# A change to a kernel

A Trainium2 kernel in raw Bass. Each change is traced through the code before it is run; then its result is given, and at the end why.

## The inputs

From the reference program:

~~~python
D_MODEL = 1024
BATCH = 1
SEQ = 256
DEPTH = 2
HEAD_DIM = 64
ROPE_THETA = 500000.0
ROPE_FRAC = 4
EPS = 1e-6
Q_BLOCK = 128
A_WIDTH = D_MODEL // 2
A_GROUPS = 4
A_GDIM = A_WIDTH // A_GROUPS
A_CHUNK = 128
B_HEADS = 8
B_QK_DIM = 32
B_V_DIM = 2 * B_QK_DIM
B_WIDTH = B_HEADS * B_V_DIM
C_WIDTH = D_MODEL // 2
C_KERNEL = 31
D_HEADS = 8
D_KV_GROUPS = 2
D_WIDTH = D_HEADS * HEAD_DIM
CMP_BLOCK = 32
CMP_STRIDE = 16
CMP_HIDDEN = 2 * HEAD_DIM
SLC_BLOCK = 64
SLC_TOPK = 16
WINDOW = 512
MEM_TOKENS = 256
M_HEADS = 4
M_WIDTH = M_HEADS * HEAD_DIM
MIX_WIDTH = A_WIDTH + B_WIDTH + M_WIDTH
EVEN_SPLITS = (A_WIDTH, A_WIDTH, A_WIDTH,
               2 * B_HEADS * B_QK_DIM, 2 * B_HEADS * B_QK_DIM, B_WIDTH, B_WIDTH,
               M_WIDTH, M_WIDTH)
ODD_SPLITS = (C_WIDTH, C_WIDTH, C_WIDTH,
              D_WIDTH, 6 * D_KV_GROUPS * HEAD_DIM, 3 * D_HEADS, D_WIDTH,
              M_WIDTH, M_WIDTH)
EVEN_IN = sum(EVEN_SPLITS)
ODD_IN = sum(ODD_SPLITS)
D_RNN = D_MODEL
def setup_inputs(seed=0):
    out = dict(first_inputs(seed))
    for name, value in second_inputs(seed + 1).items():
        if name != "x":
            out[name + "_2"] = value
    return out
def setup_inputs(seed=0):
    import zlib
    import numpy as np
    out = dict(_drawn_inputs(seed))
    spreads = {}
    factors = {'mem_norm': 7.841,
     'l0_a_vnorm': 4.243,
     'l0_b_qnorm': 2.963,
     'l0_b_knorm': 2.703,
     'l0_b_lk1': 2.986,
     'l0_b_lq2': 8.0,
     'l0_b_subln': 3.196,
     'l0_m_qnorm': 8.0,
     'l0_m_knorm': 8.0,
     'l1_c_conv_b': 3.689,
     'l1_c_norm': 3.106,
     'l1_d_qnorm': 7.143,
     'l1_d_knorm': 7.319,
     'l1_d_cmp_pos_k': 8.0,
     'l1_d_cmp_pos_v': 8.0,
     'l1_m_qnorm': 8.0,
     'l1_m_knorm': 8.0,
     'norm_mix_g_2': 2.896,
     'norm_ffn_g_2': 3.319,
     'lru_ba_2': 8.0,
     'lru_bx_2': 5.959,
     'kv_ada_b_2': 6.417,
     'kv_norm_g_2': 8.0,
     'mla_kv_latent_g_2': 8.0,
     'mla_q_latent_g_2': 8.0,
     'final_g_2': 2.812}
    for name, (base, spread) in spreads.items():
        noise = np.random.default_rng([zlib.crc32(name.encode()), seed]).standard_normal(out[name].shape)
        drawn = base * np.exp(spread * noise) if base else spread * noise
        out[name] = __import__('jax').numpy.asarray(drawn.astype(out[name].dtype))
    for name, factor in factors.items():
        out[name] = (out[name] * factor).astype(out[name].dtype)
    return out
~~~

## The kernel

This version passes the check below. Parts that the changes do not touch are left out, as marked.

~~~python
import math
from contextlib import ExitStack
import numpy as np
import concourse.bass as bass
from concourse import mybir
F32 = mybir.dt.float32
F32R = mybir.dt.float32r
I32 = mybir.dt.int32
U32 = mybir.dt.uint32
ALU = mybir.AluOpType
ACT = mybir.ActivationFunctionType
AX = mybir.AxisListType
P = 128
S = 256
NT = S // P
D = 1024
KD = D // P
# ... lines 18 to 20 left out
B_HEADS, B_DK, B_DV = 8, 32, 64
M_HEADS, HD = 4, 64
D_HEADS, D_GROUPS = 8, 2
A_GROUPS = 4
C_KERNEL, C_BLOCKS = 31, 4
CMP_BLOCK, CMP_STRIDE = 32, 16
N_CMP = (S - CMP_BLOCK) // CMP_STRIDE + 1
MIX = 1280
KMIX = MIX // P
LAM_INIT = 0.8 - 0.6 * math.exp(-0.3)
ROPE_THETA, ROPE_THETA_2 = 500000.0, 10000.0
EVEN_IN, ODD_IN = 4096, 3864
# ... lines 33 to 36 left out
PEER_HEADS, N_KEYS, TOPK = 8, 128, 16
SLOTS = PEER_HEADS * TOPK
TWO_PI = 2.0 * math.pi
EVEN_RANGES = [(0, 1024, "gelu_tanh"), (1024, 1536, "silu"), (1536, 3072, "copy"), (3072, 3584, "silu"),
# ... lines 41 to 62 left out
        self.own, self.counts, self.eng = own, counts, None
    def on(self, eng):
        self.eng = eng
        return self
    def __call__(self, ins, sem=None, wait=True):
        sem = self.own if sem is None else sem
# ... lines 69 to 74 left out
def build(nc, I, out, upto=99):
    ctx = ExitStack()
    counts = {}
    lasting = lambda name: ctx.enter_context(nc.semaphore(name))
    of_stage, cleared = [], []
    def sem(name):
        of_stage.append(nc.alloc_semaphore(name))
        return of_stage[-1]
# ... lines 83 to 97 left out
    at = [BASE]
# ... lines 99 to 107 left out
    GM = place("gain_mod", [P, 5, KD])
    ident = place("ident", [P, P])
# ... lines 110 to 116 left out
    at[0] = AUX
# ... lines 118 to 120 left out
    HT = place("h_t", [P, KD, S])
# ... lines 122 to 124 left out
    PANELS = at[0]
# ... lines 126 to 130 left out
    def C(name, i=0, n=1):
        return COLS[:, col[name] + i:col[name] + i + n]
    SLOT = KMIX * 512 * 4
    WORK = max(PANELS + 2 * SLOT, RINGS + 53248)
    WORK_END = WORK + N_KEYS * S * 4
    assert WORK_END <= TOP, (WORK_END, TOP)
    slots = [nc.alloc_sbuf_tensor_at(f"panel{i}", [P, SLOT // 4], F32, offset=o)
             for i, o in enumerate((PANELS, PANELS + SLOT, WORK_END - SLOT))]
# ... lines 139 to 150 left out
    zone = Zone()
    bank_pair = nc.alloc_psum_tensor("bank_pair", [P, 2, 512], F32)
    banks = [bank_pair[:, i, :] for i in range(2)] + [nc.alloc_psum_tensor(f"bank{i}", [P, 512], F32) for i in range(2, 8)]
# ... lines 154 to 156 left out
    acc_ready = lasting("acc_ready")
# ... lines 158 to 174 left out
    ODD_PANELS = ((0, 512), (512, 512), (1536, 512), (2048, 512), (2560, 512), (3352, 512), (3072, 280), (1024, 512))
# ... lines 176 to 220 left out
    def wait_panel(pe, i):
        pe.wait_ge(loaded[i % 3], dma_value[i])
    owners = []
    def acc_bank(g):
        return banks[g % 4]
    def wait_acc_free(pe, g):
        if g >= 4:
            o = owners[g - 4]
            pe.wait_ge(acc_free[o], owners[:g - 3].count(o))
# ... lines 230 to 240 left out
        for _ in range(n):
# ... lines 242 to 256 left out
        def load(self, sp, steps):
            while self.loads < min((self.steps_planned + steps) // 2 + 3, self.total // 2):
                q = self.loads
                if q >= 3:
                    sp.wait_ge(mod_used, q - 2)
                sp.dma_start(mod_ring[:, q % 3, :], mod_tiles[q]).then_inc(mod_loaded[q % 3], 16)
                self.loads += 1
            self.steps_planned += steps
        def add(self, f, dve, steps):
            for _ in range(min(steps, self.total - self.steps)):
                q = self.steps // 2
                if self.steps % 2:
                    dve.wait_ge(mod_loaded[q % 3], 16 * (q // 3) + 16)
                    w = mod_ring[:, q % 3, :]
                    f(nc.vector.scalar_tensor_tensor(w, w, 1.0, CROW[:, :], ALU.mult, ALU.mult,
                                                     accum_out=MOD[:, q:q + 1]), mod_used)
                self.steps += 1
    modulation = Modulation()
    def project(name, lhs, evac, owner, K=KD, width=None, chunks=None, ahead=3, mod_steps=0,
                beside=None, norm_next=False):
        if not stage():
            return
        ps = pn[name]
# ... lines 280 to 285 left out
        owners.extend(owner(i, t) for i, _, _, _, t in todo)
        m0 = modulation.steps
        plan = mod_steps if type(mod_steps) is list else [mod_steps] * len(todo)
        before = lambda j: m0 + sum(plan[:max(j, 0)])
# ... lines 290 to 324 left out
    def project_split(name, src, evac, owner, K=KD, parts=None, mod_steps=0, norm_next=False):
# ... lines 326 to 329 left out
        ps = pn[name]
# ... lines 331 to 335 left out
        src_high, src_low, w_high, w_low, used = (
            sem(f"split{n}_{x}") for x in ("src_high", "src_low", "w_high", "w_low", "used"))
# ... lines 338 to 416 left out
        zone.at = mark
    def project_rows(name, rows, order, evac, normed_at, gains=None, gated=False, ready=None, at_act=None, at_dve=None,
# ... lines 419 to 424 left out
        ps = pn[name]
# ... lines 426 to 436 left out
        turned, src_high, src_low, w_high, w_low, used = (
            sem(f"rows{n}_{x}") for x in ("turned", "src_high", "src_low", "w_high", "w_low", "used"))
# ... lines 439 to 462 left out
        with StageBlock() as block:
# ... lines 464 to 470 left out
            def _(pe):
                def turn(m):
                    if m - 4 >= plain:
                        pe.wait_ge(src_low, m - 3 - plain)
                    elif m >= 4:
                        pe.wait_ge(src_high, m - 3)
                    if m in ready:
                        pe.wait_ge(*ready[m])
                    for t in range(NT):
                        last = nc.tensor.transpose(banks[4 + m % 4][:, t * P:(t + 1) * P], rows(order[m], t), ident[:, :])
                    last.then_inc(turned, 1)
                for m in range(3):
                    turn(m)
                for q, (i, m) in enumerate(slices):
# ... lines 485 to 494 left out
                    else:
# ... lines 496 to 501 left out
                        high, low = ring[:, n % 4, 0, :], ring[:, n % 4, 1, :]
# ... lines 503 to 574 left out
        zone.at = mark
        return xn
    def project_t(name, w_of, groups, ks, rhs, evac, owner, ahead=3, mod_steps=0):
        if not stage():
            return
        ps = pn[name]
# ... lines 581 to 622 left out
    def inverse_root(f, v, y, t, mean_done, root_done, eng, done=None):
# ... lines 624 to 641 left out
    def turned_rows(xn, jobs):
        n = Stage.count
        tr_done, turned_act, turned_dve = (sem(f"norm{n}_{x}") for x in ("transposed", "turned_act", "turned_dve"))
        def on_act(act):
            for k in range(1, KD, 2):
                act.wait_ge(tr_done, k + 1)
                got = banks[4 + k % 4][:, 0:S]
                for d, mult, add in jobs:
                    if add is None:
                        ins = nc.scalar.activation(d[:, k, :], got, ACT.Copy, scale=mult[:, k:k + 1])
                    else:
                        ins = nc.scalar.activation(d[:, k, :], got, ACT.Identity, scale=mult[:, k:k + 1], bias=add[:, k:k + 1])
                    ins.then_inc(turned_act, 1)
        def on_dve(dve):
            for k in range(0, KD, 2):
                dve.wait_ge(tr_done, k + 1)
                got = banks[4 + k % 4][:, 0:S]
                for d, mult, add in jobs:
                    if add is None:
                        ins = nc.vector.tensor_scalar(d[:, k, :], got, mult[:, k:k + 1], None, ALU.mult)
                    else:
                        ins = nc.vector.tensor_scalar(d[:, k, :], got, mult[:, k:k + 1], add[:, k:k + 1], ALU.mult, ALU.add)
                    ins.then_inc(turned_dve, 1)
        def there(eng, k):
            eng.wait_ge(turned_act if k % 2 else turned_dve, len(jobs) * (k // 2 + 1))
        def turn(pe, k):
            if k >= 4:
                there(pe, k - 4)
            for t in range(NT):
                last = nc.tensor.transpose(banks[4 + k % 4][:, t * P:(t + 1) * P], xn[:, t, k * P:(k + 1) * P], ident[:, :])
            last.then_inc(tr_done, 1)
        def ahead(pe, k):
            if k == 0:
                for m in range(3):
                    turn(pe, m)
            there(pe, k)
        def behind(pe, k):
            if k + 3 < KD:
                turn(pe, k + 3)
        return on_act, on_dve, there, ahead, behind
# ... lines 682 to 739 left out
        at, c = [], 0
        for src, _, _, _ in todo:
# ... lines 742 to 791 left out
    def ropes(f, eng, todo, half, tmp):
        before = None
        room = tmp.shape[1] // 2
        used = [0, 0]
# ... lines 796 to 817 left out
    def attention(steps, score_banks=(0, 1, 6, 7), beside=None):
# ... lines 819 to 838 left out
        with StageBlock() as block:
            @block.tensor
            def _(pe):
                for s in range(N + VALUE):
# ... lines 843 to 866 left out
                    if s >= VALUE:
# ... lines 868 to 871 left out
                        for x in range(rows(w)):
                            tiles = w["nk"][x] // P
# ... lines 874 to 916 left out
                    f(nc.vector.tensor_tensor_reduce(out, got, mask, scale=-w["scale"], scalar=3.0e38, op0=ALU.add, op1=ALU.min,
                                                     accum_out=neg_max[:, u % 16:u % 16 + 1]), maxed, wait=False)
# ... lines 919 to 966 left out
        zone.at = mark
# ... lines 968 to 1024 left out
    def first_block():
# ... lines 1026 to 1030 left out
        ps = pn["mkv"]
# ... lines 1032 to 1035 left out
        src_high, src_low, w_high, w_low, used = (sem(f"first_{x}") for x in ("src_high", "src_low", "w_high", "w_low", "used"))
# ... lines 1037 to 1048 left out
        with StageBlock() as block:
# ... lines 1050 to 1067 left out
            def _(pe):
                def turn(who, lo, hi):
                    _, _, done, _, _ = jobs[who]
                    if lo == 0:
                        pe.wait_ge(ident_ready, 1)
                        pe.wait_ge(done["normed_dve"], 1)
                        pe.wait_ge(done["normed_act"], 1)
                    for k in range(lo, hi):
                        if k >= 4:
                            pe.wait_ge(done["copied_act" if k % 2 else "copied_dve"], k // 2 - 1)
                        elif who == "x":
                            pe.wait_ge(of_mem["copied_act" if k % 2 else "copied_dve"], KD // 2)
                        for t in range(NT):
                            last = nc.tensor.transpose(banks[4 + k % 4][:, t * P:(t + 1) * P], xn[:, t, k * P:(k + 1) * P],
                                                       ident[:, :])
                        last.then_inc(done["turned"], 1)
                turn("mem", 0, 4)
                for q in range(2 * KD):
# ... lines 1086 to 1089 left out
                    high, low = ring[:, q % 4, 0, :], ring[:, q % 4, 1, :]
# ... lines 1091 to 1106 left out
            def _(act):
# ... lines 1108 to 1119 left out
                def scale(who):
# ... lines 1121 to 1168 left out
            def _(dve):
# ... lines 1170 to 1180 left out
                def scale(who):
# ... lines 1182 to 1244 left out
    def ranges_evac(dst, ranges, width):
        def evac(f, who, i, t, bank, free):
            c0 = i * 512
            n = min(512, width - c0)
            parts = [(max(a, c0), min(b, c0 + n), fn) for a, b, fn in ranges if max(a, c0) < min(b, c0 + n)]
            for j, (a, b, fn) in enumerate(parts):
                last = j == len(parts) - 1
                if who == "v":
                    ins = nc.vector.tensor_copy(dst[:, t, a:b], bank[:, a - c0:b - c0])
                else:
                    ins = nc.scalar.activation(dst[:, t, a:b], bank[:, a - c0:b - c0], FUNCS[fn])
                f(ins, free if last else None, wait=False)
# ... lines 1257 to 1271 left out
    def add_to_x(gate=None):
        def evac(f, who, i, t, bank, free, x_done=None):
            xs = X[:, t, i * 512:(i + 1) * 512]
            if gate is None:
                f(nc.vector.tensor_tensor(xs, bank[:, :], xs, ALU.add), free)
            else:
                tmp = gate[1][:, 0:512]
                f(nc.vector.tensor_tensor(tmp, bank[:, :], gate[0][:, i * 512:(i + 1) * 512], ALU.mult), free)
                f(nc.vector.tensor_tensor(xs, tmp, xs, ALU.add), x_done)
        return evac
    MIX_ORDER = (0, 1, 2, 3, 8, 9, 4, 5, 6, 7)
    zone.at = behind_rows
# ... lines 1284 to 1301 left out
    MQT = lambda h, t: P0[:, t, 2048 + h * P:2048 + (h + 1) * P]
# ... lines 1303 to 1307 left out
    def even_input():
# ... lines 1309 to 1311 left out
        ps = pn["even_in"]
# ... lines 1313 to 1316 left out
        src_high, src_low, w_high, w_low, used = (sem(f"even_{x}") for x in ("src_high", "src_low", "w_high", "w_low", "used"))
# ... lines 1318 to 1344 left out
        def wait_used(eng, q):
# ... lines 1346 to 1348 left out
            else:
                eng.wait_ge(used, i * (KD - 1) + k + 1)
        at = {}
        def dve_work(f, dve):
# ... lines 1353 to 1380 left out
            f(v.tensor_tensor(lam[:, 2:3], lam[:, 1:2], lam[:, 0:1], ALU.subtract), wait=False)
# ... lines 1382 to 1385 left out
            for b, batch in enumerate(batches):
# ... lines 1387 to 1425 left out
                if b == 0:
                    for e in batch:
# ... lines 1428 to 1437 left out
                        f(v.tensor_tensor(x1, tmp[0], tmp[1], ALU.subtract), normed[0], wait=False)
# ... lines 1439 to 1453 left out
        with StageBlock() as block:
# ... lines 1455 to 1462 left out
            def _(dve):
# ... lines 1464 to 1467 left out
                for q, (i, k) in enumerate(slices):
                    if i == 0:
                        dve.wait_ge(src_high, k + 1)
                        nc.vector.tensor_tensor(HTL[:, k, :], HT[:, k, :], HTH[:, k, :].bitcast(F32), ALU.subtract)\
                            .then_inc(src_low, 1)
# ... lines 1473 to 1476 left out
                    if q:
                        dve.wait_ge(w_high, q)
                        w = slots[ps[i] % 3][:, k * 512:(k + 1) * 512]
                        nc.vector.tensor_tensor(ring[:, q % 4, 1, :], w, ring[:, q % 4, 0, :].bitcast(F32), ALU.subtract)\
                            .then_inc(w_low, 1)
# ... lines 1482 to 1506 left out
            def _(pe):
                def turn(name):
                    if name == "normed2":
                        pe.wait_ge(mem_normed, 1)
                        for l in range(2):
                            for b in range(2):
                                for t in range(NT):
                                    c = (2 * b + t) * P
                                    last = nc.tensor.transpose(banks[4 + l][:, c:c + P],
                                                               P0[:, t, MEM_K + 256 * l + b * P:MEM_K + 256 * l + (b + 1) * P],
                                                               ident[:, :])
                            last.then_inc(mem_turned, 1)
                    if name == "normed0":
                        pe.wait_ge(mem_copied, 2)
                        pe.wait_ge(normed[0], 4 * NT)
                        for i, a in enumerate((1536, 2048)):
                            for t in range(NT):
                                for b in range(4):
                                    last = nc.tensor.transpose(banks[4 + 2 * i + t][:, b * P:(b + 1) * P],
                                                               P0[:, t, a + b * P:a + (b + 1) * P], ident[:, :])
                                last.then_inc(qk_turned, 1)
                    if name == "normed1":
                        pe.wait_ge(normed[1], 2 * NT)
                        pe.wait_ge(qk_copied, 2)
                        for t in range(NT):
                            for b in range(2):
                                last = nc.tensor.transpose(banks[4][:, (2 * t + b) * P:(2 * t + b + 1) * P],
                                                           P0[:, t, 3584 + b * P:3584 + (b + 1) * P], ident[:, :])
                        last.then_inc(mq_turned, 1)
                        pe.wait_ge(masked, 1)
                        pe.wait_ge(qk_copied, 4)
                        for t in range(NT):
                            for g in range(A_GROUPS):
                                last = nc.tensor.matmul(banks[5 + t][:, g * P:(g + 1) * P], wst[:, g, :],
                                                        P0[:, t, 512 + g * P:512 + (g + 1) * P], start=True, stop=True)
                            last.then_inc(z_done, 1)
                for q, (i, k) in enumerate(slices):
# ... lines 1544 to 1548 left out
                    if q == 0:
# ... lines 1550 to 1553 left out
                        last.then_inc(used, 1)
                        continue
                    if i == 0:
                        pe.wait_ge(src_low, k + 1)
                    pe.wait_ge(w_low, q)
                    high, low = ring[:, q % 4, 0, :], ring[:, q % 4, 1, :]
                    for t in range(NT):
# ... lines 1561 to 1564 left out
                        if k == KD - 1:
                            last.then_inc(acc_ready, 1)
                    if k < KD - 1:
                        last.then_inc(used, 1)
# ... lines 1569 to 1571 left out
            def _(act):
                f = act_f.on(act)
                evac = ranges_evac(P0, EVEN_RANGES, EVEN_IN)
                def evacuate(i):
                    for t in range(NT):
                        act.wait_ge(acc_ready, g0 + 2 * i + t + 1)
# ... lines 1578 to 1593 left out
                def copy_mem():
                    for l in range(2):
                        act.wait_ge(mem_turned, l + 1)
                        nc.scalar.activation(MKT[:, l, :, :].rearrange("p b s -> p (b s)"), banks[4 + l][:, :], ACT.Copy,
                                             scale=C("mem_k_gain", l)).then_inc(mem_copied, 1)
# ... lines 1599 to 1623 left out
                for q, (i, k) in enumerate(slices):
# ... lines 1625 to 1639 left out
                    if i == 0:
                        nc.scalar.activation(HTH[:, k, :], HT[:, k, :], ACT.Copy).then_inc(src_high, 1)
# ... lines 1642 to 1645 left out
                    if q:
                        w = slots[ps[i] % 3][:, k * 512:(k + 1) * 512]
                        nc.scalar.activation(ring[:, q % 4, 0, :], w, ACT.Copy).then_inc(w_high, 1)
# ... lines 1649 to 1677 left out
        zone.at = mark
    even_input()
    steps = []
    for h in range(B_HEADS):
        for t in range(NT):
            nk = (t + 1) * P
            steps.append(dict(qT=[QT[:, 2 * h + m, t * P:(t + 1) * P] for m in range(2)],
                              kT=[KT((2 * h + m) // 4, t + 1) for m in range(2)], nk=[nk, nk],
                              v=[[P0[:, k, 2560 + h * B_DV:2560 + (h + 1) * B_DV] for k in range(t + 1)]] * 2,
                              scale=B_DK ** -0.5, mask=causal[:, S - nk:S], lam=lam[:, 2:3], coef=None,
# ... lines 1688 to 1719 left out
        zone.at = subln_end
# ... lines 1721 to 1724 left out
    odd_rows = even_output()
    zone.at = keep_first
# ... lines 1727 to 1729 left out
    odd_mix_end = zone.at
# ... lines 1731 to 1743 left out
    def conv_tile(name, shape):
        nonlocal conv_room
        t = nc.alloc_sbuf_tensor_at(name, shape, F32, offset=conv_room)
# ... lines 1747 to 1749 left out
    CT = conv_tile("conv_in_t", [P, C_BLOCKS, PAD + S])
    CY = conv_tile("conv_out_t", [P, C_BLOCKS, S])
# ... lines 1752 to 1757 stand in the diff
    HID = zone("cmp_hidden", [P, 2, D_GROUPS, N_CMP])
    HIDV = zone("cmp_hidden_heads", [P, D_HEADS, CMP_STRIDE])
# ... lines 1760 to 1763 left out
    PC = zone("cmp_probs", [P, NT, D_HEADS, CMP_STRIDE])
# ... lines 1765 to 1777 stand in the diff
            return
        ps, pc = pn["odd_in"], pn["cmp"][0]
        gc = first_group[pc]
        owners.extend("a" * 2 * (len(ps) + 1))
        group = lambda j: first_group[ps[j // 2]] + j % 2
        evacuated = lambda j: owners[:group(j) + 1].count("a")
        hidden_done = owners[:gc + 2].count("a")
        (cleared_d, glu_done, glu_turned, conv_in, raw_doubled, raw_turned, raw_copied, operand_ready, hid_spread, k_cmp_done,
         k_cmp_copied, v_cmp_done, v_cmp_stored, q_turned, q_copied, k_turned, k_copied, m_turned, k_cmp_turned, conv_done,
         conv_turned) = (
            sem(f"odd_{x}") for x in (
                "cleared", "glu_done", "glu_turned", "conv_in", "raw_doubled", "raw_turned", "raw_copied", "operand_ready",
                "hidden_spread", "k_cmp_done", "k_cmp_copied", "v_cmp_done", "v_cmp_stored", "q_turned", "q_copied", "k_turned",
# ... lines 1791 to 1797 stand in the diff
        COLS0, COLS1, M_COL, C_COL = slice(0, 24), slice(24, 34), 24, 32
        with StageBlock() as block:
# ... lines 1800 to 1807 stand in the diff
            def _(pe):
                def beside(j):
                    if j == 4:
                        for t in range(NT):
                            pe.wait_ge(glu_done, 1)
                            for b in range(C_BLOCKS):
                                last = nc.tensor.transpose(banks[6 + t][:, b * P:(b + 1) * P], P1[:, t, b * P:(b + 1) * P],
                                                           ident[:, :])
                            last.then_inc(glu_turned, 1)
                    if j == 8:
                        pe.wait_ge(raw_doubled, 2 * NT)
                        for i in range(2):
                            for g in range(D_GROUPS):
                                for t in range(NT):
                                    c = (2 * g + t) * P
                                    last = nc.tensor.transpose(banks[4 + i][:, c:c + P],
                                                               RAW2[:, t, i, g].rearrange("p a d -> p (a d)"), ident[:, :])
                            last.then_inc(raw_turned, 1)
                    if j == 11:
# ... lines 1827 to 1829 left out
                        for i in range(2):
# ... lines 1831 to 1835 left out
                            last.then_inc(acc_ready, 1)
# ... lines 1837 to 1860 left out
                    if j == 15:
                        pe.wait_ge(normed[1], 3)
                        pe.wait_ge(v_cmp_stored, 1)
                        for t in range(NT):
                            for b in range(2):
                                c = (2 * b + t) * P
                                last = nc.tensor.transpose(banks[5][:, c:c + P], P1[:, t, M_Q + b * P:M_Q + (b + 1) * P],
                                                           ident[:, :])
                        last.then_inc(m_turned, 1)
                        pe.wait_ge(k_copied, 1)
                        nc.tensor.transpose(banks[4][:, 0:N_CMP], KC[:, :, :].rearrange("p g d -> p (g d)"),
                                            ident[0:N_CMP, 0:N_CMP]).then_inc(k_cmp_turned, 1)
                        pe.wait_ge(conv_done, 1)
                        pe.wait_ge(q_copied, NT)
                        for t in range(NT):
                            for b in range(C_BLOCKS):
# ... lines 1877 to 1896 stand in the diff
            def _(act):
                f = act_f.on(act)
                def evac(*js):
                    for j in js:
                        n0, n = ODD_PANELS[j // 2]
                        t, bank = j % 2, acc_bank(group(j))
                        act.wait_ge(acc_ready, group(j) + 1)
                        parts = [(max(a, n0), min(b, n0 + n), fn) for a, b, fn in ODD_RANGES if max(a, n0) < min(b, n0 + n)]
                        for a, b, fn in parts:
                            last = nc.scalar.activation(P1[:, t, a:b], bank[:, a - n0:b - n0], FUNCS[fn])
                            if b == n0 + n:
                                last.then_inc(acc_free["a"], 1)
# ... lines 1909 to 1912 left out
                    nc.scalar.activation(room[:, o:o + 2 * w].rearrange("p (t w) -> p t w", t=NT), flat(a, w), ACT.Square)\
                        .then_inc(squared[b], 1)
# ... lines 1915 to 1928 stand in the diff
                for t in range(NT):
                    for i in range(2):
# ... lines 1931 to 1934 left out
                evac(8)
# ... lines 1936 to 1939 left out
                evac(9)
                squares(0, K_WIN, P, 1280, 9)
                evac(10)
                root(0, COLS0)
                evac(11)
                squares(1, M_Q, 256, 0, 11)
                for i in range(2):
                    act.wait_ge(acc_ready, gc + i + 1)
# ... lines 1948 to 1953 left out
                evac(12)
# ... lines 1955 to 1958 left out
                nc.scalar.activation(room[0:N_CMP, 512:512 + P], KC[:, :, :].rearrange("p g d -> p (g d)"), ACT.Square)\
                    .then_inc(squared[1], 1)
# ... lines 1961 to 1966 stand in the diff
                        r = slice(HD * j, HD * j + HD)
                        last = nc.scalar.activation(DQT[r, j::2, t * P:(t + 1) * P],
# ... lines 1969 to 1972 left out
                evac(15)
                act.wait_ge(m_turned, 1)
                for j in range(2):
                    r = slice(HD * j, HD * j + HD)
                    nc.scalar.activation(MQT[r, j::2, :], banks[5][r, :].rearrange("p (b s) -> p b s", b=2), ACT.Copy)
# ... lines 1978 to 1980 left out
            def _(dve):
# ... lines 1982 to 1985 left out
                def conv(lo, hi):
                    for k in range(lo, hi):
                        ready()
                        for b in range(C_BLOCKS):
                            w = C("l1_c_conv_w", C_BLOCKS * k + b)
                            if k == 0:
                                ins = v.tensor_scalar(CY[:, b, :], CT[:, b, 0:S], w, C("l1_c_conv_b", b), ALU.mult, ALU.add)
# ... lines 1993 to 2004 left out
                    ready()
                    f(v.tensor_tensor(y, y, u, ALU.mult), wait=False)
# ... lines 2007 to 2018 stand in the diff
                    for odd in range(2):
                        r = slice(HD * odd, HD * odd + HD)
                        steps = RT[r, i, :, :].rearrange("p g (m j) -> p j g m", j=CMP_STRIDE)
                        for late in range(2):
                            ks = slice(late * CMP_K // 2, (late + 1) * CMP_K // 2)
                            f(v.tensor_tensor(OP[r, i, ks, :, :], steps[:, odd::2, :, late:late + N_CMP],
                                              POST[r, i, ks].unsqueeze(2).unsqueeze(3)
# ... lines 2026 to 2031 stand in the diff
                    f(v.tensor_reduce(ss[:, 0, c:c + G], room[:, o:o + 2 * w].rearrange("p (g d) -> p g d", d=HD), AX.X, ALU.add),
# ... lines 2033 to 2060 left out
                for x1, x2, tmp in turns:
                    f(v.tensor_tensor(x1, tmp[0], tmp[1], ALU.subtract), normed[0], wait=False)
# ... lines 2063 to 2091 left out
                f(v.tensor_tensor(x1, tmp[0], tmp[1], ALU.subtract), normed[1], wait=False)
# ... lines 2093 to 2098 left out
            def _(pool):
                f = pool_f.on(pool)
                f(nc.gpsimd.memset(CT[:, :, 0:PAD], 0.0))
                f(nc.gpsimd.memset(ss[:, 0, COLS1], 1.0))
# ... lines 2103 to 2115 stand in the diff
    for h in range(D_HEADS):
        g = h // (D_HEADS // D_GROUPS)
        for j, v0 in enumerate((2432, 2688)):
            steps.append(dict(qT=[dq(h)[:, t * P:(t + 1) * P] for t in range(NT)], kT=[KDT[:, j, 0:(t + 1) * P] for t in range(NT)],
                              v=[[P1[:, k, v0 + g * HD:v0 + (g + 1) * HD] for k in range(t + 1)] for t in range(NT)],
                              nk=[(t + 1) * P for t in range(NT)], scale=HD ** -0.5,
# ... lines 2122 to 2149 left out
    def cmp_att_act(f, act, i):
        if i == 1:
            for t in range(NT):
                act.wait_ge(cmp_shifted, t + 1)
                f(nc.scalar.activation(PC[:, t, :, 0:N_CMP], PC[:, t, :, 0:N_CMP], ACT.Exp), cmp_exped, wait=False)
# ... lines 2155 to 2199 left out
    def gain_work(jobs, a, b):
        def work(f):
            f(nc.vector.tensor_tensor(MOD[:, a:b], MOD[:, a:b], C("ada_b_2", a, b - a), ALU.add))
            for i, scale, gain in jobs:
                f(nc.vector.scalar_tensor_tensor(GM[:, i, :], scale, 1.0, gain, ALU.add, ALU.mult), wait=False)
# ... lines 2205 to 2238 left out
        zone.at = odd_mix_end
# ... lines 2240 to 2245 left out
    zone.at = WORK
# ... lines 2247 to 2274 left out
        zone.at = mark
# ... lines 2276 to 2290 left out
    def lru_block():
# ... lines 2292 to 2297 left out
        at = {job: g0 + n for n, job in enumerate(order)}
# ... lines 2299 to 2310 left out
        turned_act, turned_dve, _, turn_ahead, turn_behind = turned_rows(lru_rows, [(HT, GM[:, 0, :], sh1)])
        with StageBlock() as block:
# ... lines 2313 to 2329 left out
            def _(pe):
                def wide_group(g, w, cols):
# ... lines 2332 to 2341 left out
                    last.then_inc(acc_ready, 1)
                for job in order:
# ... lines 2344 to 2349 left out
                    else:
# ... lines 2351 to 2359 left out
                        last.then_inc(acc_ready, 1)
# ... lines 2361 to 2366 left out
                for n, half in enumerate(halves):
                    for i in range(2):
                        w = slots[outs[i] % 3][:, 0:KD * 512].rearrange("p (k n) -> p k n", k=KD)
                        for t in range(NT):
# ... lines 2371 to 2378 left out
                            if n:
                                last.then_inc(acc_ready, 1)
                keep_streaming(banks[7], 8)
            @block.scalar
            def _(act):
# ... lines 2384 to 2386 left out
                def gelu(n):
                    g = at[("gel", n)]
                    act.wait_ge(acc_ready, g + 1)
                    freed(nc.scalar.activation(GT[:, 2 * n:2 * n + 2, :].rearrange("p a b -> p (a b)"), acc_bank(g)[:, :], ACT.Gelu))
                def sigmoids(n):
                    for kind, dst, name in (("r", R, "lru_ba_2"), ("i", IG, "lru_bx_2")):
                        g = at[(kind, n)]
                        act.wait_ge(acc_ready, g + 1)
# ... lines 2395 to 2403 left out
                def root(n):
                    act.wait_ge(m_ready, n + 1)
                    nc.scalar.activation(TH[:, halves[n], :], TH[:, halves[n], :], ACT.Sqrt, scale=-1.0).then_inc(root_ready, 1)
# ... lines 2407 to 2409 left out
                for n in range(4):
                    g = at[("rec", n)]
                    act.wait_ge(acc_ready, g + 1)
# ... lines 2413 to 2532 left out
    def peer(l, q_name, rows_in, jobs_in, gate_cols, normed_at=None, gains=None):
        zone.at = WORK
        zone.limit = WORK_END - SLOT
# ... lines 2536 to 2565 left out
        if stage():
# ... lines 2567 to 2570 left out
            scored, sc_ready, keys_done, decode_in, decoded, exp_in, exp_out, high = (
# ... lines 2572 to 2575 left out
            turned_act, turned_dve, turned_there, turn_ahead, turn_behind = turned_rows(rows_in, jobs_in)
# ... lines 2577 to 2982 left out
        if stage():
# ... lines 2984 to 2986 left out
            ut_high, ut_low, acted, summed, gelued, w_full, w_high, weighted, applied = (
# ... lines 2988 to 3032 left out
            with StageBlock() as block:
# ... lines 3034 to 3082 left out
                def _(pe):
# ... lines 3084 to 3093 left out
                    def apply(b, k, final, opens=False):
                        pe.wait_ge(v_low, b + 1)
                        pe.wait_ge(weighted, b + 1)
                        high, low = weights_at(b)
# ... lines 3098 to 3205 left out
                def _(dve):
# ... lines 3207 to 3225 left out
                    def weigh(b, s):
# ... lines 3227 to 3231 left out
                        high, low = weights_at(b)
# ... lines 3233 to 3289 left out
        zone.at = WORK
        return XN
    zone.at = WORK
    HKV = zone("h_kv_t", [P, KD, S])
    latent_start = zone.at
    next_sh1, next_sc1, _, _, next_sc2, _ = mods(48)
    def latent_gains(f):
        f(nc.vector.tensor_tensor(MOD[:, 48:112], MOD[:, 48:112], C("ada_b_2", 48, 64), ALU.add))
        for i, scale, gain in ((2, next_sc1, C("norm_mix_g_2", 8, 8)), (3, next_sc2, C("norm_ffn_g_2", 8, 8)),
                               (4, MOD[:, 104:112], C("kv_norm_g_2", 0, 8))):
# ... lines 3300 to 3303 left out
    zone.at = latent_start
# ... lines 3305 to 3329 left out
    def latent_input():
# ... lines 3331 to 3341 left out
        turned_act, turned_dve, _, turn_ahead, turn_behind = turned_rows(
# ... lines 3343 to 3566 left out
        zone.at = WORK
# ... lines 3568 to 3608 left out
    tiles = (len(rows) + P - 1) // P
# ... lines 3610 to 3646 left out
~~~

## The check

Each version is built for the chip and then run in the instruction-level simulator with its race detector on. The run must end, and the outputs must be finite and agree with the reference within bounds. A version can fail by a data race, a semaphore race, a deadlock, NaN or inf, wrong values, a read of memory that it has not written, or a refusal by the build. The simulator fills memory that was never written with NaN and refuses most reads of bytes that still belong to an earlier tile. The race detector takes semaphore waits and drains, with what follows from them, as order. Queue order serves between TensorE's matmuls and transposes, except in the row-tile case below; on another engine it does not order a compute instruction's write after an earlier compute instruction's read, whatever the distance. It also counts as data races, when nothing orders them, two engines on one PSUM bank and 32-partition quadrant, reads included; two matmuls from different row tiles of one tiling mode into one bank and quadrant; and two Pool instructions in which different Q7 cores both read or both write the same 16 partitions, the cores being counted from each operand's start partition. A wait on an engine's compute instruction covers its earlier compute instructions. Most reads of SBUF or PSUM bytes last written under another tensor's name are refused, padding included.

## Change 1, to the kernel above

~~~diff
--- before.py
+++ after.py
@@ -1752,6 +1752,8 @@
     CN = conv_tile("conv_out", [P, NT, 512])
     cgain = conv_tile("c_norm", [P, 512])
     load_early.append((cgain[:, :], bcast(I["l1_c_norm"])))
+    SRC_HIGH = nc.alloc_sbuf_tensor_at("odd_src_high", [P, KD, S], F32R, offset=zone.at)
+    SRC_LOW = nc.alloc_sbuf_tensor_at("odd_src_low", [P, KD, S], F32R, offset=odd_mix_end - NT * MIX * 4)
     DQT = zone("d_q_t", [P, D_HEADS, S])
     KDT = zone("d_k_t", [P, 2, S])
     MQT = zone("m_q_t", [P, M_HEADS, S])
@@ -1765,13 +1767,18 @@
     PCT = zone("cmp_probs_t", [P, NT, P])
     cst = zone("cmp_stats", [P, 2, NT, D_HEADS])
     cmp_mark = zone.at
+    HIGH_RING = [nc.alloc_sbuf_tensor_at(f"odd_w_high{i}", [P, 512], F32R, offset=zone.at + i * 2048) for i in range(2)]
     RT = zone("cmp_raw_t", [P, 2, D_GROUPS, S])
     OPN = D_GROUPS * N_CMP
     OPS = zone("cmp_operand", [P, 2 * CMP_K * OPN + P - OPN])
     OP = OPS[:, 0:2 * CMP_K * OPN].rearrange("p (i k g n) -> p i k g n", i=2, k=CMP_K, g=D_GROUPS)
+    HIGH_RING += [nc.alloc_sbuf_tensor_at(f"odd_w_high{i + 2}", [P, 512], F32R, offset=zone.at + i * 2048) for i in range(2)]
     RAW2 = zone("cmp_raw_twice", [P, NT, 2, D_GROUPS, 2, HD])
     room = zone("square_room", [P, 1536])
     K_SLC, K_WIN, M_Q = 2304, 2560, 3352
+    SPLIT = 3
+    LOW_SLOTS = [nc.alloc_sbuf_tensor_at(f"odd_w_low{i}", [P, SLOT // 4], F32R, offset=o)
+                 for i, o in enumerate((PANELS, PANELS + SLOT, WORK_END - SLOT))]
     dq = lambda h: DQT[:, 2 * (h % 4) + h // 4, :]
     def odd_input():
         if not stage():
@@ -1791,7 +1798,19 @@
                 "k_copied", "m_turned", "k_cmp_turned", "conv_done", "conv_turned"))
         squared, mean_done, root_done, normed = (
             [sem(f"odd_{x}{b}") for b in range(2)] for x in ("squared", "means", "roots", "normed"))
-        turned_act, turned_dve, _, turn_ahead, turn_behind = turned_rows(odd_rows, [(HT, C("l1_norm", 0, 8), None)])
+        rows_turned, plain_act, plain_dve, src_high, src_low, w_high, w_low, used = (
+            sem(f"odd_{x}") for x in ("rows_turned", "src_plain_act", "src_plain_dve", "src_high", "src_low", "w_high", "w_low",
+                                      "w_used"))
+        norm_gain = lambda k: C("l1_norm", k)
+        turned_bank = lambda k: banks[4 + k % 4][:, 0:S]
+        slice_in = lambda tiles, i, k: tiles[ps[i] % 3][:, k * 512:(k + 1) * 512]
+        high_of = lambda i, k: HIGH_RING[(i * KD + k) % 4][:, :]
+        def wait_high_used(eng, q):
+            i, k = divmod(q, KD)
+            if k == KD - 1:
+                eng.wait_ge(acc_ready, group(2 * i + 1) + 1)
+            else:
+                eng.wait_ge(used, i * (KD - 1) + k + 1)
         flat = lambda a, w: P1[:, :, a:a + w]
         heads = lambda a, w: P1[:, :, a:a + w].rearrange("p t (g d) -> p t g d", d=HD)
         rows_of = [(1536, 512, dg[:, 0, :], 0, 0), (K_SLC, P, dg[:, 1, :], 1024, 16), (K_WIN, P, dg[:, 1, :], 1280, 20)]
@@ -1800,8 +1819,9 @@
             @block.sync
             def _(sp):
                 issue_early(sp)
-                modulation.load(sp, 28)
+                tiles_ahead = {ps[0]: 6, ps[1]: 8, ps[3]: 4, ps[4]: 10}
                 for p in range(ps[0], ps[-1] + 1):
+                    modulation.load(sp, tiles_ahead.get(p, 0))
                     load_panels(sp, p + 3)
             v0 = small[0]
             @block.tensor
@@ -1877,20 +1897,48 @@
                                 last = nc.tensor.transpose(banks[6 + t][:, b * P:(b + 1) * P], CY[:, b, t * P:(t + 1) * P],
                                                            ident[:, :])
                             last.then_inc(conv_turned, 1)
-                for i, p in enumerate(ps):
-                    n = ODD_PANELS[i][1]
+                def turn(k):
+                    if k >= 4:
+                        pe.wait_ge(src_low, k - 3)
+                        pe.wait_ge(plain_act if k % 2 else plain_dve, (k - 4) // 2 + 1)
+                    for t in range(NT):
+                        last = nc.tensor.transpose(banks[4 + k % 4][:, t * P:(t + 1) * P], odd_rows[:, t, k * P:(k + 1) * P],
+                                                   ident[:, :])
+                    last.then_inc(rows_turned, 1)
+                for k in range(3):
+                    turn(k)
+                for i in range(SPLIT):
+                    wait_acc_free(pe, group(2 * i))
+                    wait_acc_free(pe, group(2 * i + 1))
+                    for k in range(KD):
+                        if i == 0:
+                            pe.wait_ge(src_low, k + 1)
+                        pe.wait_ge(w_low, i * KD + k + 1)
+                        high, low = high_of(i, k), slice_in(LOW_SLOTS, i, k)
+                        for t in range(NT):
+                            for x, (lhs, w) in enumerate(((SRC_HIGH, high), (SRC_HIGH, low), (SRC_LOW, high))):
+                                last = nc.tensor.matmul(acc_bank(group(2 * i + t))[:, :], lhs[:, k, t * P:(t + 1) * P], w,
+                                                        start=(k == 0 and x == 0), stop=(k == KD - 1 and x == 2))
+                            if k == KD - 1:
+                                last.then_inc(acc_ready, 1)
+                        if k < KD - 1:
+                            last.then_inc(used, 1)
+                        if i == 0 and k + 3 < KD:
+                            turn(k + 3)
+                        if i == 2 and k == 2:
+                            beside(4)
+                pe.wait_ge(plain_act, KD // 2)
+                pe.wait_ge(plain_dve, KD // 2)
+                for i in range(SPLIT, len(ps)):
+                    p, n = ps[i], ODD_PANELS[i][1]
                     w = slots[p % 3][:, 0:KD * n].rearrange("p (k n) -> p k n", k=KD)
                     wait_panel(pe, p)
                     for t in range(NT):
                         j = 2 * i + t
                         wait_acc_free(pe, group(j))
                         for k in range(KD):
-                            if j == 0:
-                                turn_ahead(pe, k)
                             last = nc.tensor.matmul(acc_bank(group(j))[:, 0:n], HT[:, k, t * P:(t + 1) * P], w[:, k, :],
                                                     start=(k == 0), stop=(k == KD - 1))
-                            if j == 0:
-                                turn_behind(pe, k)
                         last.then_inc(acc_ready, 1)
                         beside(j)
             @block.scalar
@@ -1915,14 +1963,33 @@
                 def root(b, cols):
                     act.wait_ge(mean_done[b], 1)
                     nc.scalar.activation(ss[:, 1, cols], ss[:, 0, cols], ACT.Sqrt).then_inc(root_done[b], 1)
-                turned_act(act)
-                evac(0, 1, 2, 3, 4)
+                def round_w(i, lo, hi):
+                    for k in range(lo, hi):
+                        q = i * KD + k
+                        if k == 0:
+                            wait_panel(act, ps[i])
+                        if q >= 4:
+                            wait_high_used(act, q - 4)
+                        nc.scalar.activation(high_of(i, k), slice_in(slots, i, k), ACT.Copy).then_inc(w_high, 1)
+                for k in range(KD):
+                    act.wait_ge(rows_turned, k + 1)
+                    nc.scalar.activation(SRC_HIGH[:, k, :], turned_bank(k), ACT.Copy, scale=norm_gain(k)).then_inc(src_high, 1)
+                    if k % 2:
+                        nc.scalar.activation(HT[:, k, :], turned_bank(k), ACT.Copy, scale=norm_gain(k)).then_inc(plain_act, 1)
+                    round_w(0, k, k + 1)
+                round_w(1, 0, 4)
+                evac(0, 1)
+                round_w(1, 4, KD)
+                round_w(2, 0, 4)
+                evac(2, 3)
+                round_w(2, 4, KD - 1)
                 act.wait_ge(cleared_d, 1)
                 for t in range(NT):
                     act.wait_ge(glu_turned, t + 1)
                     nc.scalar.activation(CT[:, :, PAD + t * P:PAD + (t + 1) * P],
                                          banks[6 + t][:, :].rearrange("p (b c) -> p b c", b=C_BLOCKS), ACT.Copy).then_inc(conv_in, 1)
-                evac(5)
+                round_w(2, KD - 1, KD)
+                evac(4, 5)
                 squares(0, 1536, 512, 0, 5)
                 evac(6, 7)
                 act.wait_ge(acc_free["a"], evacuated(7))
@@ -1961,6 +2028,7 @@
                 evac(13)
                 root(1, COLS1)
                 evac(14)
+                act.wait_ge(cleared_d, 2)
                 for t in range(NT):
                     act.wait_ge(q_turned, t + 1)
                     for j in range(2):
@@ -2007,12 +2075,39 @@
                 def means(cols, n, done):
                     ready()
                     f(v.tensor_scalar(ss[:, 0, cols], ss[:, 0, cols], 1.0 / n, EPS, ALU.mult, ALU.add), done, wait=False)
-                turned_dve(dve)
-                modulation.add(f, dve, 28)
+                def lower_w(i, k):
+                    if k == 0:
+                        wait_panel(dve, ps[i])
+                    dve.wait_ge(w_high, i * KD + k + 1)
+                    v.tensor_tensor(slice_in(LOW_SLOTS, i, k), slice_in(slots, i, k), high_of(i, k).bitcast(F32), ALU.subtract)\
+                        .then_inc(w_low, 1)
+                for k in range(KD):
+                    dve.wait_ge(src_high, k + 1)
+                    if k % 2 == 0:
+                        v.scalar_tensor_tensor(SRC_LOW[:, k, :], turned_bank(k), norm_gain(k), SRC_HIGH[:, k, :].bitcast(F32),
+                                               ALU.mult, ALU.subtract).then_inc(src_low, 1)
+                        v.tensor_scalar(HT[:, k, :], turned_bank(k), norm_gain(k), None, ALU.mult).then_inc(plain_dve, 1)
+                    else:
+                        dve.wait_ge(plain_act, k // 2 + 1)
+                        v.tensor_tensor(SRC_LOW[:, k, :], HT[:, k, :], SRC_HIGH[:, k, :].bitcast(F32), ALU.subtract)                            .then_inc(src_low, 1)
+                    lower_w(0, k)
+                    if k in (3, 6):
+                        modulation.add(f, dve, 2)
+                for k in range(KD):
+                    lower_w(1, k)
+                    if k < 5:
+                        modulation.add(f, dve, 2)
+                for k in range(4):
+                    lower_w(2, k)
                 dve.wait_ge(acc_free["a"], evacuated(3))
                 v.tensor_tensor(flat(0, 512), flat(0, 512), flat(512, 512), ALU.mult).then_inc(glu_done, 1)
+                for k in range(4, KD):
+                    lower_w(2, k)
+                    if k == 5:
+                        modulation.add(f, dve, 2)
                 dve.wait_ge(conv_in, NT)
                 conv(0, 14)
+                modulation.add(f, dve, 8)
                 for i in range(2):
                     dve.wait_ge(raw_copied, i + 1)
                     dve.wait_ge(small_loaded, v0)
@@ -2026,6 +2121,7 @@
                                               .broadcast_to([HD, CMP_K // 2, D_GROUPS, N_CMP]), ALU.add),
                               operand_ready, wait=False)
                 conv(14, 17)
+                modulation.add(f, dve, 4)
                 dve.wait_ge(squared[0], 3)
                 for a, w, _, o, c in rows_of:
                     G = 2 * w // HD
@@ -2103,13 +2199,15 @@
                 f(nc.gpsimd.memset(HIDV[:, :, :], 0.0))
                 f(nc.gpsimd.memset(KCT[:, :], 0.0))
                 f(nc.gpsimd.memset(OPS[:, 2 * CMP_K * OPN:], 0.0))
-                for T in (DQT[:, :, :], MQT[:, :, :], PC[:, :, :, :]):
+                for T in (MQT[:, :, :], PC[:, :, :, :]):
                     f(nc.gpsimd.memset(T, 0.0))
                 f(nc.gpsimd.memset(own_rows[:, :], 1.0))
                 f(nc.gpsimd.affine_select(out=own_rows[:, :], in_=own_rows[:, :], compare_op=ALU.is_ge, fill=0.0, base=0,
                                           pattern=[[-CMP_STRIDE, D_HEADS]], channel_multiplier=1))
                 f(nc.gpsimd.affine_select(out=own_rows[:, :], in_=own_rows[:, :], compare_op=ALU.is_ge, fill=0.0,
                                           base=CMP_STRIDE - 1, pattern=[[CMP_STRIDE, D_HEADS]], channel_multiplier=-1), cleared_d)
+                pool.wait_ge(acc_ready, group(2 * SPLIT - 1) + 1)
+                f(nc.gpsimd.memset(DQT[:, :, :], 0.0), cleared_d)
     odd_input()
     zone.at = cmp_mark
     steps = memory_steps(1, lambda h, t: MQT[:, h, t * P:(t + 1) * P], mix[:, :, 1024:1280])
~~~

### Trace

1. Hunks in order.
   - SRC_HIGH (F32R, KD*S*4 = 8192 B) goes at the zone cursor before DQT. SRC_LOW (8192 B) goes at `odd_mix_end - NT * MIX * 4`.
   - HIGH_RING gets two 2048 B tiles at RT's start and two after OPS. LOW_SLOTS rename the three panel slots as F32R, and SPLIT = 3.
   - Eight semaphores replace the three of `turned_rows`; `wait_high_used` is new.
   - SP: 28 modulation steps are spread as 6, 8, 4, 10.
   - PE: panels 0 to 2 become three F32R products per slice. Turns use banks 4 to 7, accumulators banks 0 to 3, and `beside(4)` moves to i=2, k=2.
   - ACT: new rounding and source loops, and a wait for `cleared_d` 2.
   - DVE: new low parts and spread modulation.
   - Pool: DQT's memset moves behind `acc_ready`.

2. Does SRC_HIGH collide with DQT? DQT is 8*256*4 = 8192 B, so the two have the same size. Pool waits `acc_ready, group(2 * SPLIT - 1) + 1`, which is the last split matmul. PE waited for `src_low`, and DVE waited for `src_high` before that, so all SRC_HIGH accesses come earlier. ACT's DQT writes come after `act.wait_ge(cleared_d, 2)`. Only Pool increments `cleared_d`, first on the affine_select and then on the memset, so each value has one source.

3. Is each ring tile free for later owners? RT is 2*2*256*4 = 4096 B, and two ring tiles are 4096 B. RAW2 is 2*2*2*2*64*4 = 4096 B, again two tiles. If the zone aligns RAW2 upward, the upper tiles start in the gap after OPS and still clear the OPS tail that Pool clears. ACT passes `evac(4, 5)`, hence group(5)'s `acc_ready`, before its later raw-copy steps. The lines of those copies are left out. `beside(8)` is later still, and new names are written before PE reads them.

4. Are the PSUM banks of the turns shared by two engines at once?
   - k=0: ACT reads bank 4 for SRC_HIGH, and DVE waits `src_high` 1 before reading bank 4 twice. ACT does not return to that bank for even k.
   - k=1: ACT reads bank 5 twice. DVE waits `plain_act` 1 and reads HT from SBUF, not the bank.
   - `turn(4)` waits `src_low` 1 and `plain_dve` 1; `turn(5)` waits `src_low` 2 and `plain_act` 1; `turn(7)` waits `src_low` 4 and `plain_act` 2.
   - Each covers every reader of the earlier contents, reads against reads included, which the Trainium skill's PSUM page counts as a collision.

5. `beside(4)` writes banks 6 and 7, last read for k=6 and k=7. Is that ordered? PE has waited `w_low` 19, a DVE instruction later than DVE's HT write of k=6 and its wait for `plain_act` 4. ACT's read of bank 7 is therefore covered, as is DVE's of bank 6. `glu_done` is later still.

6. High ring by numbers. For q=4 ACT waits q=0, `used` 1. For q=7, in place of `used`, the reuse at q=11 waits `acc_ready` group(1)+1. For q=12 the value is 1*7+0+1 = 8, which is i=1, k=0's increment. For q=23 it waits for q=19, 2*7+3+1 = 18. The PE's use also follows DVE's read through `w_low`, so the overwrite is ordered against both readers.

7. Low slots: DVE waits `wait_panel` and `w_high`, so ACT's read of the slice is complete. It then reads the panel name and writes the same bytes, element for element, under the low name. PE reads only the low name for panels 0 to 2, all of width 512, so `k * 512` matches the slot layout. The next load's wait inside `load_panels` is left out. The split loop gives the same two `acc_ready` increments per panel as before, after the last read of the slot.

8. Can the new order deadlock around `beside(4)`?
   - It needs `glu_done`, which follows `lower_w(2,3)` (`w_high` 20) and `evacuated(3)`.
   - ACT gives `round_w(2,0..3)`, needing q=12..15 used, all in i=1, then `evac(2, 3)`, needing group(3) complete. None of it needs i=2.
   - `round_w(2,4..6)` needs q=16..18. The increment for q=18 is issued before `beside(4)`, as `used` stands above it.
   - ACT then copies the turns, and `round_w(2,7)` needs q=19. PE reaches that after `beside(4)`, with `w_low` 20 already there. DVE's 21 to 24 follow. No cycle.

9. Accumulators: i=2 waits for the owners four groups earlier, groups of j=0 and 1. ACT's `evac(0, 1)` precedes `round_w(1,4)`, so those are free. `round_w(1,0..3)` before it needs only i=0. Each t has its own bank, with start at k=0, x=0 and stop at k=7, x=2.

10. Modulation count on DVE: 2*2 + 5*2 + 2 + 8 + 4 = 28, equal to 6+8+4+10. With three tiles ahead, the load at ps[0] needs three tiles used. Two come in i=0 and one after `lower_w(1,0)`, whose panel was loaded before this stage. At ps[1] seven are needed, reached at `lower_w(1,4)`, still panel 1. At ps[3] nine are needed. Eight come by `lower_w(2,5)`, and the ninth is in the add of 8 after conv, with its tile loaded already. At ps[4] fourteen are needed. These follow `raw_copied`, from `beside(8)` on panel 4, which was loaded at ps[1]. Could SP hold back a needed panel? Panel 5 is requested at ps[2], before that wait, so the loop closes.

11. Is HT complete when read? PE waits `plain_act` 4 and `plain_dve` 4 before i=3; the even and odd slices are four each. The removed `turn_ahead` waits are replaced by these.

12. Operand legality: `scalar_tensor_tensor` has one PSUM tensor, one SBUF tensor and a [P,1] pointer. F32R outputs of ACT Copy and DVE subtract occur in the printed `even_input`, and the matmul operands are all F32R. Value: high plus low restores the fp32 source and weight; only low*low is dropped. `low` for even k is turned*gain minus high, matching ACT's scale.

13. Places that remain unseen: where `odd_rows` lies, what sits below `odd_mix_end`, and `conv_room`. `odd_rows` is read until `turn(7)` while SRC_LOW and HIGH_RING are written. The size subtracted is that of one [P, NT, MIX] mix, and SRC_LOW's 8192 B fits its 10240 B. No printed line shows an overlap, nor a write of mix in this stage.

14. No fault is met in the printed lines. The riskiest access is SRC_LOW and the ring beside `odd_rows`, whose placement is left out. Among the visible ones it is the memset over SRC_HIGH, closed by `pool.wait_ge(acc_ready, group(2 * SPLIT - 1) + 1)`. The forecast is a pass.

Verdict before the run: it passes the check (chance of passing: 75 in 100).

### Result

The version passed the check. It also gave the right result on a Trainium2 chip.

## Why change 1 passed

A near version failed with a data race:

~~~text
PsumBankConflict: PSUM bank conflict (core 0): Activation READ(bank4) and the earlier DVE READ(bank4) both use PSUM bank 4, partitions 0-31, and nothing orders them: the earlier instruction is DVE instruction #418 and engine Activation is only synchronized with DVE instructions through #417.
[cut]
~~~

From that version to this one:

~~~diff
--- before.py
+++ after.py
@@ -1975,7 +1975,7 @@
                     act.wait_ge(rows_turned, k + 1)
                     nc.scalar.activation(SRC_HIGH[:, k, :], turned_bank(k), ACT.Copy, scale=norm_gain(k)).then_inc(src_high, 1)
-                    round_w(0, k, k + 1)
                     if k % 2:
                         nc.scalar.activation(HT[:, k, :], turned_bank(k), ACT.Copy, scale=norm_gain(k)).then_inc(plain_act, 1)
+                    round_w(0, k, k + 1)
                 round_w(1, 0, 4)
                 evac(0, 1)
@@ -2083,10 +2083,12 @@
                         .then_inc(w_low, 1)
                 for k in range(KD):
+                    dve.wait_ge(src_high, k + 1)
                     if k % 2 == 0:
-                        dve.wait_ge(rows_turned, k + 1)
+                        v.scalar_tensor_tensor(SRC_LOW[:, k, :], turned_bank(k), norm_gain(k), SRC_HIGH[:, k, :].bitcast(F32),
+                                               ALU.mult, ALU.subtract).then_inc(src_low, 1)
                         v.tensor_scalar(HT[:, k, :], turned_bank(k), norm_gain(k), None, ALU.mult).then_inc(plain_dve, 1)
-                    dve.wait_ge(src_high, k + 1)
-                    v.scalar_tensor_tensor(SRC_LOW[:, k, :], turned_bank(k), norm_gain(k), SRC_HIGH[:, k, :].bitcast(F32),
-                                           ALU.mult, ALU.subtract).then_inc(src_low, 1)
+                    else:
+                        dve.wait_ge(plain_act, k // 2 + 1)
+                        v.tensor_tensor(SRC_LOW[:, k, :], HT[:, k, :], SRC_HIGH[:, k, :].bitcast(F32), ALU.subtract)                            .then_inc(src_low, 1)
                     lower_w(0, k)
                     if k in (3, 6):
~~~

The easiest place to break was the two engines' reads of the turned rows in banks 4 to 7. ACT reads each bank for `SRC_HIGH`; DVE needs the same bank for even k. The line that keeps it right is `dve.wait_ge(src_high, k + 1)`, now ahead of both DVE bank reads. For odd k ACT reads the bank twice, and DVE waits `plain_act` and takes `HT` from SBUF, so it never touches the bank. `turn(k)` then waits `src_low` k-3 and a plain count before refilling the bank, which covers all readers.

The near version let DVE run the `HT` `tensor_scalar` for even k after only `rows_turned`, the same wait ACT's `SRC_HIGH` copy has. Two engines then read one bank and quadrant unordered. The message names Activation READ(bank4) against DVE READ(bank4). It does not name the instructions; that pair, at k=0 or 4, is likely. For odd k the near DVE read also had no order against ACT's `HT` copy; no run shows that conflict.

The rule, that two engines' reads of one bank and quadrant collide, is in the message and in the Trainium skill's PSUM page. This version was right on a chip; the near one there is not run.

The trace in hindsight. The forecast was right. Step 4 decided it: for k=0 it paired ACT's and DVE's reads of bank 4 and closed them by `src_high`, for k=1 it found that DVE waits `plain_act` and reads HT from SBUF, not bank 5, and it noted that reads against reads collide. Step 14 ranked `SRC_LOW` and the `SRC_HIGH` memset as riskier than those reads. Steps 3, 7 and 13 leaned on left-out lines: the raw copies, `load_panels`, and the places of `odd_rows` and `conv_room`. The pass settles those doubts for this build in the simulator.

To carry over. When a change makes two engines read one quadrant of a turned PSUM bank, check that a semaphore orders every pair of those reads: waiting on the same producer orders neither reader against the other.
